# Two-layer hybrid step with retention, pooling, attention and gated feed-forward blocks

A Trainium2 kernel in Tile, and a series of changes to it. Each change is traced through the code, then its result is given.

The kernel carries nine 128-token tiles, one prompt tile and eight sample tiles, through retention with pooling, a feed-forward block, attention and a second feed-forward block. Activations sit in `O`, their transposed hi/lo halves and the weight units sit in `RR` and `M2`, and `mm3` adds three products per hi/lo pair in PSUM banks. `Ada` units compute the modulation from `w_ada` and, after the first sixteen, are slipped between projections through `hook()`. ScalarE and VectorE evacuate and split, GpSimd does small powers and stores, and DMAs bring most weights through `RAW`. Buffers are column ranges reused by hand, and Tile derives the waits between conflicting accesses to them from the order in which the code writes the accesses.

## The inputs

The reference program's inputs, by name, type and shape:

~~~text
x_prompt: float32 [1, 128, 1024]
x_sample: float32 [1, 1024, 1024]
state_ret: float32 [1, 1, 2, 4, 128, 256]
cache_k: float32 [1, 1, 256, 2, 128]
cache_v: float32 [1, 1, 256, 2, 128]
c: float32 [1, 1024]
c_ctx: float32 [1024]
w_ada: float32 [2, 1024, 6144]
b_ada: float32 [2, 6144]
norm_gain: float32 [2, 4, 1024]
w_ffn_in: float32 [2, 1024, 5632]
w_ffn_out: float32 [2, 2816, 1024]
w_in_even: float32 [1, 1024, 3584]
ret_decay_logit: float32 [1, 2, 4]
ret_gn_gain: float32 [1, 1024]
pool_w: float32 [1, 4, 128, 128]
pool_scale: float32 [1, 512]
w_out_even: float32 [1, 1536, 1024]
w_qkv: float32 [1, 1024, 1536]
q_norm_gain: float32 [1, 128]
k_norm_gain: float32 [1, 128]
w_o: float32 [1, 1024, 1024]
~~~

## The kernel

This version passes the check below.

~~~python
import math
from contextlib import ExitStack
import numpy as np
import concourse.bass as bass
import concourse.tile as tile
from concourse import mybir
from concourse._compat import with_exitstack
F32 = mybir.dt.float32
F32R = mybir.dt.float32r
ACTF = mybir.ActivationFunctionType
ALU = mybir.AluOpType
AX = mybir.AxisListType
D = 1024
KD = 8
NT = 9
NG = 3
GT = 384
EPS = 1e-6
DFF = 2816
NPAIR = 11
SCALE = 128.0 ** -0.5
WIN = (2, 4, 8, 16)
UPAD = 1176
C_ID, C_COL, C_RAT, C_SET, C_ROPE = 0, 128, 132, 196, 708
C_ALL = 708 + 2048
def shape_constants():
    p = np.arange(128, dtype=np.float32)[:, None]
    n = np.arange(128, dtype=np.float32)[None, :]
    c = np.zeros((128, C_ALL), np.float32)
    c[:, C_ID:C_ID + 128] = np.eye(128, dtype=np.float32)
    c[:, C_COL:C_COL + 4] = np.concatenate([p + 1, 128 - p, 127 - p, p], axis=1)
    i = np.arange(8)
    for g, w in enumerate(WIN):
        h = w // 2
        c[:, C_RAT + 16 * g:C_RAT + 16 * g + 8] = (w / np.minimum(w, i + h)).astype(np.float32)
        c[:, C_RAT + 16 * g + 8:C_RAT + 16 * g + 16] = (w / np.minimum(w, 8 - i + h)).astype(np.float32)
    c[:, C_SET:C_SET + 128] = np.maximum(n - p, 0)
    c[:, C_SET + 128:C_SET + 256] = np.maximum(p - n, 0)
    c[:, C_SET + 256:C_SET + 384] = n >= p
    c[:, C_SET + 384:C_SET + 512] = p >= n
    fr = (np.float32(10000.0) ** (-np.arange(32, dtype=np.float32) / np.float32(32.0))).astype(np.float32)
    for t in range(8):
        tok = np.arange(128) + 128 * t
        for half, pos in enumerate((tok // 64, tok % 64)):
            ang = pos.astype(np.float32)[:, None] * fr[None, :]
            co, si = np.cos(ang), np.sin(ang)
            b = C_ROPE + 256 * t + 64 * half
            c[:, b:b + 32] = co
            c[:, b + 32:b + 64] = co
            c[:, b + 128:b + 160] = si
            c[:, b + 160:b + 192] = -si
    return c
@with_exitstack
def hybrid_step_kernel(ctx: ExitStack, tc: tile.TileContext, a: dict, outs: list):
    nc = tc.nc
    y_prompt, y_sample, new_state, new_ck, new_cv = outs
    cst = a["consts"]
    base = ctx.enter_context(tc.tile_pool(name="base", bufs=1))
    psp = ctx.enter_context(tc.tile_pool(name="psp", bufs=1, space=bass.MemoryType.PSUM))
    drp = ctx.enter_context(tc.tile_pool(name="drp", bufs=1, space=bass.MemoryType.DRAM))
    RR = base.tile([128, 26624], F32R, name="RR")
    O = base.tile([128, KD, NT * 128], F32, name="O")
    RAW = base.tile([128, 2, 1024], F32, name="RAW")
    XGT = base.tile([128, 5248], F32, name="XGT")
    XG, T = XGT[:, 0:4096], XGT[:, 4096:5248]
    CT = base.tile([128, 196], F32, name="CT")
    CV = base.tile([128, 64], F32, name="CV")
    modT = base.tile([128, 2, 48, 2], F32, name="modT")
    SC = base.tile([128, 4, KD, 2], F32, name="SC")
    SM = base.tile([128, 64], F32, name="SM")
    PW = base.tile([128, 96], F32, name="PW")
    PS = psp.tile([128, 4096], F32, name="PS")
    pool1, pool2 = {}, {}
    def open_mid1(dt):
        if pool1:
            pool1.pop("cm").__exit__(None, None, None)
        cm = tc.tile_pool(name=f"mid1{dt == F32R}", bufs=1, side="left", reuse_waits="tile")
        pool1["cm"] = cm
        return cm.__enter__().tile([128, 5120], dt, name=f"MID1{dt == F32R}")
    def open_mid2(dt):
        if pool2:
            pool2.pop("cm").__exit__(None, None, None)
        cm = tc.tile_pool(name=f"mid2{dt == F32R}", bufs=1, side="right", reuse_waits="tile")
        pool2["cm"] = cm
        return cm.__enter__().tile([128, 4096], dt, name=f"MID2{dt == F32R}")
    M1 = open_mid1(F32)
    M2 = open_mid2(F32)
    ident = CT[:, C_ID:C_ID + 128]
    nhalf = PW[:, 56:64]
    def bank(i, n=1):
        return PS[:, i * 512:(i + n) * 512]
    def h_hi(g):
        return RR[:, g * 6144:g * 6144 + 3072].rearrange("p (k t) -> p k t", k=KD)
    def h_lo(g):
        return RR[:, g * 6144 + 3072:g * 6144 + 6144].rearrange("p (k t) -> p k t", k=KD)
    def h_unit(u):
        b = RR[:, u * 2048:(u + 1) * 2048]
        return b[:, 0:1024], b[:, 1024:2048]
    mid2r = {}
    def w_unit(i):
        if i < 4:
            b = RR[:, 18432 + i * 2048:18432 + (i + 1) * 2048]
        else:
            b = mid2r["t"][:, (i - 4) * 2048:(i - 3) * 2048]
        return b[:, 0:1024], b[:, 1024:2048]
    def w_pair(i):
        b = RR[:, 18432 + i * 2048:18432 + (i + 2) * 2048]
        return (b[:, 0:2048].rearrange("p (k f) -> p k f", k=KD),
                b[:, 2048:4096].rearrange("p (k f) -> p k f", k=KD))
    def tok(t):
        return O[:, :, t * 128:(t + 1) * 128]
    ring = {"raw": 0, "sm": 0, "t": 0, "raws": [RAW[:, 0], RAW[:, 1]]}
    def sm(n=1):
        i = ring["sm"]
        if i + n > 64:
            i = 0
        ring["sm"] = i + n
        return SM[:, i:i + n]
    def raw():
        rs = ring["raws"]
        ring["raw"] += 1
        return rs[ring["raw"] % len(rs)]
    def split(hi, lo, src):
        nc.scalar.copy(hi, src)
        nc.vector.tensor_sub(lo, src, hi)
    def load_unit(src, hl, k=None):
        r = raw()
        hi, lo = hl
        if k:
            nc.sync.dma_start(out=r.rearrange("p (k f) -> p k f", k=k), in_=src)
        else:
            nc.sync.dma_start(out=r, in_=src)
        split(hi, lo, r)
    def load_pair(src, hl):
        hi, lo = hl
        for s in range(2):
            load_unit(src[:, 4 * s:4 * s + 4], (hi[:, 4 * s:4 * s + 4].rearrange("p k f -> p (k f)"),
                                               lo[:, 4 * s:4 * s + 4].rearrange("p k f -> p (k f)")), k=4)
    def mm3(out, items, first=True, last=True):
        n = 3 * len(items)
        c = 0
        for lh, ll, rh, rl in items:
            for x, y in ((lh, rh), (lh, rl), (ll, rh)):
                nc.tensor.matmul(out=out, lhsT=x, rhs=y, start=(first and c == 0), stop=(last and c == n - 1))
                c += 1
    def rstd_of(ss, n, w=1):
        r = sm(w)
        nc.gpsimd.tensor_scalar(r, ss, 1.0 / n, EPS, op0=ALU.mult, op1=ALU.add)
        nc.gpsimd.tensor_tensor(r, r, nhalf[:, 0:w], op=ALU.pow)
        return r
    def ttmp():
        i = ring["t"]
        ring["t"] = (i + 1) % 3
        return T[:, i * 384:(i + 1) * 384]
    x_scr = [[drp.tile([128, D], F32, name=f"x{s}_{t}") for t in range(NT)] for s in range(3)]
    g_scr = [[[drp.tile([1, D], F32, name=f"g{l}_{s}_{k}") for k in range(2)] for s in range(2)] for l in range(2)]
    def x_in(t):
        return a["x_prompt"][0] if t == 0 else a["x_sample"][0, (t - 1) * 128:t * 128, :]
    def x_out(t):
        return y_prompt[0] if t == 0 else y_sample[0, (t - 1) * 128:t * 128, :]
    XB = [XG[:, 0:1024], XG[:, 1024:2048]]
    GB = [XG[:, 2048:3072], XG[:, 3072:4096]]
    def load_gates(l, s):
        for k in range(2):
            nc.sync.dma_start(out=GB[k], in_=g_scr[l][s][k][0:1, :].broadcast_to([128, D]))
    def chain(t, src, xs, xd, junk, last=False):
        xb = XB[t % 2]
        nc.sync.dma_start(out=xb, in_=xs)
        ot = tok(t)
        ss = sm()
        if len(src.shape) == 2:
            src = src.rearrange("p (k f) -> p k f", k=KD)
        nc.scalar.activation(junk, src, ACTF.Square, accum_out=ss)
        r = rstd_of(ss, D)
        g = GB[0 if t == 0 else 1].rearrange("p (k f) -> p k f", k=KD)
        x3 = xb.rearrange("p (k f) -> p k f", k=KD)
        nc.vector.scalar_tensor_tensor(ot, src, r, g, op0=ALU.mult, op1=ALU.mult)
        nc.vector.tensor_add(x3, ot, x3)
        nc.gpsimd.dma_start(out=xd, in_=xb)
        if last:
            return
        s2 = sm()
        nc.scalar.activation(ot, x3, ACTF.Square, accum_out=s2)
        r2 = rstd_of(s2, D)
        nc.vector.tensor_scalar(ot, x3, r2, None, op0=ALU.mult)
    def hstage(g, sub, banks):
        l, second = divmod(sub, 2)
        shp = 24 if second else 0
        for k in range(KD):
            ps = bank(banks[k % len(banks)])[:, 0:GT]
            for j in range(3):
                nc.tensor.transpose(ps[:, j * 128:(j + 1) * 128], O[:, k, (3 * g + j) * 128:(3 * g + j + 1) * 128], ident)
            tm = ttmp()
            for kind, c0, c1 in (((0, 0, 128), (1, 128, 384)) if g == 0 else ((1, 0, 384),)):
                nc.scalar.activation(tm[:, c0:c1], ps[:, c0:c1], ACTF.Identity,
                                     bias=modT[:, l, shp + k, kind:kind + 1], scale=SC[:, sub, k, kind:kind + 1])
            nc.vector.tensor_copy(h_hi(g)[:, k], tm)
            nc.vector.tensor_sub(h_lo(g)[:, k], tm, h_hi(g)[:, k])
    class Ada:
        def __init__(self, l, i, bufs, brow, grow, cl, bk):
            self.l, self.i, self.bufs, self.brow, self.grow, self.cl, self.bk = l, i, bufs, brow, grow, cl, bk
            self.n = 0
        def unit(self):
            l, i, n = self.l, self.i, self.n
            k, half = divmod(n, 2)
            if n == 0:
                for kind in range(2):
                    nc.sync.dma_start(
                        out=self.brow.rearrange("(j r) c -> j r c", r=32)[:, kind, :],
                        in_=a["b_ada"][l, i * 2048:(i + 1) * 2048].rearrange("(j c) -> j c", c=512))
                if i:
                    j0 = 0 if i == 1 else 2
                    for kind in range(2):
                        nc.sync.dma_start(
                            out=self.grow.rearrange("(j r) c -> j r c", r=32)[j0:j0 + 2, kind, :],
                            in_=a["norm_gain"][l, 2 * i - 1].rearrange("(j c) -> j c", c=512))
            b = self.bufs[n % len(self.bufs)]
            c0 = i * 2048 + half * 1024
            nc.sync.dma_start(out=b, in_=a["w_ada"][l, k * 128:(k + 1) * 128, c0:c0 + 1024])
            ps = bank(self.bk)
            for jj in range(2):
                j = 2 * half + jj
                nc.tensor.matmul(out=ps[32 * j:32 * j + 32, :], lhsT=self.cl[:, k], rhs=b[:, jj * 512:(jj + 1) * 512],
                                 start=(k == 0), stop=(k == KD - 1), tile_position=(0, 32 * j))
            self.n += 1
            if self.n == 16:
                self.finish()
        def finish(self):
            l, i = self.l, self.i
            ps = bank(self.bk)
            nc.vector.tensor_add(self.brow, ps, self.brow)
            if i:
                j0 = 0 if i == 1 else 2
                nc.vector.tensor_mul(self.grow, self.brow, self.grow)
                for kind in range(2):
                    nc.gpsimd.dma_start(
                        out=g_scr[l][i - 1][kind][0].rearrange("(j c) -> j c", c=512),
                        in_=self.grow.rearrange("(j r) c -> j r c", r=32)[j0:j0 + 2, kind, :])
            for c in range(4):
                nc.tensor.transpose(ps[:, c * 128:(c + 1) * 128], self.brow[:, c * 128:(c + 1) * 128], ident)
            nc.vector.tensor_copy(
                modT[:, l, 16 * i:16 * i + 16].rearrange("p (j c) kind -> p c j kind", c=4),
                ps.rearrange("p (c j r) -> p c j r", c=4, r=32)[:, :, :, 0:2])
            if i == 0:
                s, p = 2 * l, 8
            elif i == 2:
                s, p = 2 * l + 1, 32
            else:
                return
            nc.vector.scalar_tensor_tensor(
                SC[:, s], modT[:, l, p:p + 8], 1.0,
                CV[:, 16 + 8 * s:24 + 8 * s].unsqueeze(2).to_broadcast([128, KD, 2]), op0=ALU.add, op1=ALU.mult)
    w_in = a["w_in_even"][0].rearrange("(k p) f -> p k f", p=128)
    nc.vector.memset(nhalf, -0.5)
    stg = M1[:, 0:128]
    nc.vector.memset(stg, 0.0)
    rows = [(0, a["c_ctx"].rearrange("(k p) -> k p", p=128)), (8, a["c"][0].rearrange("(k p) -> k p", p=128))]
    for s in range(4):
        rows.append((16 + 8 * s, a["norm_gain"][s // 2, 2 * (s % 2)].rearrange("(k p) -> k p", p=128)))
    rows.append((48, a["ret_gn_gain"][0].rearrange("(k p) -> k p", p=128)))
    rows.append((56, a["pool_scale"][0].rearrange("(k p) -> k p", p=128)))
    for r0, src in rows:
        nc.sync.dma_start(out=stg[r0:r0 + src.shape[0], :], in_=src)
    nc.sync.dma_start(out=CT, in_=cst[:, 0:196])
    cl = XG[:, 2816:3072].rearrange("p (k r) -> p k r", k=KD)
    nc.gpsimd.memset(XG[:, 2816:3072], 0.0)
    brow0, grow0 = M1[:, 640:1152], M1[:, 640:1152]
    nc.gpsimd.memset(brow0, 0.0)
    ps = bank(7)
    nc.tensor.transpose(ps[:, 0:128], stg, ident)
    nc.vector.tensor_copy(CV, ps[:, 0:64])
    nc.scalar.activation(cl[:, :, 0:2], CV[:, 0:16].rearrange("p (kind k) -> p k kind", kind=2), ACTF.Silu)
    def x_tile(t):
        xb = XB[t % 2]
        nc.sync.dma_start(out=xb, in_=x_in(t))
        s2 = sm()
        x3 = xb.rearrange("p (k f) -> p k f", k=KD)
        nc.scalar.activation(tok(t), x3, ACTF.Square, accum_out=s2)
        r2 = rstd_of(s2, D)
        nc.vector.tensor_scalar(tok(t), x3, r2, None, op0=ALU.mult)
    def head_cols(h):
        return (128 * h, 512 + 128 * h, 1024 + 256 * h, 2048 + 256 * h)
    for t in range(3):
        x_tile(t)
    ada = Ada(0, 0, [M1[:, 1152 + 1024 * i:2176 + 1024 * i] for i in range(3)], brow0, grow0, cl, 2)
    for _ in range(16):
        ada.unit()
    hc = head_cols(0)
    load_unit(w_in[:, :, hc[0]:hc[0] + 128], w_unit(0), k=8)
    load_unit(w_in[:, :, hc[1]:hc[1] + 128], w_unit(1), k=8)
    hstage(0, 0, [3, 4, 5, 6])
    for t in range(3, NT):
        x_tile(t)
    load_pair(w_in[:, :, hc[2]:hc[2] + 256], w_pair(2))
    lg = PW[:, 0:8]
    ex = PW[:, 8:32]
    t8 = [PW[:, 32 + 8 * i:40 + 8 * i] for i in range(3)]
    nc.sync.dma_start(out=lg, in_=a["ret_decay_logit"][0].rearrange("d h -> (d h)").unsqueeze(0).broadcast_to([128, 8]))
    ebase = PW[:, 64:88]
    nc.vector.memset(ebase, math.e)
    nc.vector.tensor_scalar(t8[0], lg, -1.0, None, op0=ALU.mult)
    nc.vector.tensor_tensor(t8[0], t8[0], lg, op=ALU.min)
    nc.gpsimd.tensor_tensor(t8[0], ebase[:, 0:8], t8[0], op=ALU.pow)
    nc.vector.tensor_scalar(t8[1], t8[0], 2.0, None, op0=ALU.add)
    nc.vector.reciprocal(t8[1], t8[1])
    nc.vector.tensor_mul(t8[0], t8[0], t8[1])
    nc.vector.tensor_mul(t8[1], t8[0], t8[0])
    nc.vector.tensor_scalar(t8[2], t8[1], 1.0 / 17, 1.0 / 15, op0=ALU.mult, op1=ALU.add)
    for m in (13, 11, 9, 7, 5, 3, 1):
        nc.vector.tensor_mul(t8[2], t8[2], t8[1])
        nc.vector.tensor_scalar(t8[2], t8[2], 1.0 / m, None, op0=ALU.add)
    nc.vector.tensor_mul(t8[2], t8[2], t8[0])
    nc.vector.tensor_scalar(lg, lg, 0.0, None, op0=ALU.min)
    nc.vector.scalar_tensor_tensor(lg, t8[2], -2.0, lg, op0=ALU.mult, op1=ALU.add)
    for i, (d, c) in enumerate(((0, 0), (1, 1), (0, 2), (1, 3))):
        nc.vector.tensor_scalar(ex[:, 4 * i:4 * i + 4], lg[:, 4 * d:4 * d + 4], CT[:, C_COL + c:C_COL + c + 1], None, op0=ALU.mult)
    nc.vector.tensor_scalar(ex[:, 16:24], lg, 128.0, None, op0=ALU.mult)
    nc.gpsimd.tensor_tensor(ex, ebase, ex, op=ALU.pow)
    nc.vector.tensor_scalar(ex[:, 0:8], ex[:, 0:8], SCALE, None, op0=ALU.mult)
    xi_f, xi_b, ze_f, ze_b = (lambda h: ex[:, h:h + 1], lambda h: ex[:, 4 + h:5 + h],
                              lambda h: ex[:, 8 + h:9 + h], lambda h: ex[:, 12 + h:13 + h])
    g_f, g_b = (lambda h: ex[:, 16 + h:17 + h], lambda h: ex[:, 20 + h:21 + h])
    msk = [XG[:, 2304 + 128 * h:2432 + 128 * h] for h in range(4)]
    cset = M1[:, 4224:4736]
    e2 = M1[:, 4736:4864]
    nc.sync.dma_start(out=cset, in_=cst[:, C_SET:C_SET + 512])
    for h in range(4):
        nc.scalar.activation(msk[h], cset[:, 0:128], ACTF.Exp, scale=lg[:, h:h + 1])
        nc.vector.scalar_tensor_tensor(msk[h], msk[h], SCALE, cset[:, 256:384], op0=ALU.mult, op1=ALU.mult)
        nc.scalar.activation(e2, cset[:, 128:256], ACTF.Exp, scale=lg[:, 4 + h:5 + h])
        nc.vector.scalar_tensor_tensor(e2, e2, SCALE, cset[:, 384:512], op0=ALU.mult, op1=ALU.mult)
        nc.vector.tensor_add(msk[h], msk[h], e2)
    for g in range(1, NG):
        hstage(g, 0, [3, 4, 5, 6])
    adabufs = O[:, 2:6].rearrange("p k t -> p (k t)")
    brow = adabufs[:, 3072:3584]
    grow = adabufs[:, 3584:4096]
    adaq = []
    def hook(n=1):
        for _ in range(n):
            if not adaq:
                return
            adaq[0].unit()
            if adaq[0].n == 16:
                adaq.pop(0)
    pbank = {"n": 0, "banks": [0, 1]}
    def pb():
        pbank["n"] += 1
        return bank(pbank["banks"][pbank["n"] % len(pbank["banks"])])
    def proj_T(slot, evac):
        hi, lo = (x.rearrange("p (k f) -> p k f", k=KD) for x in w_unit(slot))
        for g in range(NG):
            ps = pb()[:, 0:GT]
            mm3(ps, [(hi[:, k], lo[:, k], h_hi(g)[:, k], h_lo(g)[:, k]) for k in range(KD)])
            evac(g, ps)
            hook()
    def proj_N(wp, evac):
        hi, lo = wp
        for t in range(NT):
            g, j = divmod(t, 3)
            ps = pb()[:, 0:256]
            js = slice(j * 128, (j + 1) * 128)
            mm3(ps, [(h_hi(g)[:, k, js], h_lo(g)[:, k, js], hi[:, k], lo[:, k]) for k in range(KD)])
            evac(t, ps)
            hook()
    vb = M1[:, 0:2304].rearrange("p (t e) -> p t e", t=NT)
    kfb = M1[:, 2304:2816].rearrange("p (b d m) -> p b d m", b=2, d=2)
    sgb = XG[:, 0:2304].rearrange("p (t e) -> p t e", t=NT)
    yst = [XG[:, 3072 + 256 * i:3328 + 256 * i] for i in range(2)]
    ynb = [XG[:, 3584 + 256 * i:3840 + 256 * i] for i in range(2)]
    stb = [T[:, 128 * i:128 * i + 128] for i in range(2)]
    ust = T[:, 256:768]
    ST = M2.rearrange("p (c d e) -> p c d e", c=8, d=2)
    def qk_of(h):
        if h % 2 == 0:
            return M1[:, 2816:5120].rearrange("p (x t) -> p x t", x=2)
        return O[:, 6:8, :]
    def retention(h):
        qk = qk_of(h)
        T_, U_, SCb, YI, CR = bank(3), bank(4), bank(5), bank(6), bank(7)
        nc.sync.dma_start(out=ST[:, 0, 0], in_=a["state_ret"][0, 0, 0, h])
        nc.sync.dma_start(out=ST[:, 7, 1], in_=a["state_ret"][0, 0, 1, h])
        for t in range(NT):
            c = t - 1
            kp = T_[:, 0:128]
            nc.tensor.transpose(kp, qk[:, 1, t * 128:(t + 1) * 128], ident)
            kf, kb = kfb[:, t % 2, 0], kfb[:, t % 2, 1]
            if t < 8:
                nc.scalar.activation(kf, kp, ACTF.Identity, scale=ze_f(h))
                nc.tensor.matmul(out=U_[:, 0:256], lhsT=kf, rhs=vb[:, t], start=True, stop=True)
            if t != 1:
                nc.vector.tensor_scalar(kb, kp, ze_b(h), None, op0=ALU.mult)
                nc.tensor.matmul(out=U_[:, 256:512], lhsT=kb, rhs=vb[:, t], start=True, stop=True)
            if t == 0:
                nc.vector.tensor_copy(ust, U_)
                for d in range(2):
                    nc.gpsimd.dma_start(out=new_state[0, 0, d, h], in_=ust[:, 256 * d:256 * d + 256])
                continue
            if c < 7:
                nc.vector.scalar_tensor_tensor(ST[:, c + 1, 0], ST[:, c, 0], g_f(h), U_[:, 0:256], op0=ALU.mult, op1=ALU.add)
            if c > 0:
                nc.scalar.copy(ST[:, c - 1, 1], U_[:, 256:512])
        for c in range(6, -1, -1):
            nc.vector.scalar_tensor_tensor(ST[:, c, 1], ST[:, c + 1, 1], g_b(h), ST[:, c, 1], op0=ALU.mult, op1=ALU.add)
        for t in range(NT):
            c = t - 1
            qT, kT = qk[:, 0, t * 128:(t + 1) * 128], qk[:, 1, t * 128:(t + 1) * 128]
            sp = SCb[:, 0:128]
            nc.tensor.matmul(out=sp, lhsT=kT, rhs=qT, start=True, stop=True)
            st = stb[t % 2]
            nc.vector.tensor_mul(st, sp, msk[h])
            yi = YI[:, 0:256]
            nc.tensor.matmul(out=yi, lhsT=st, rhs=vb[:, t], start=True, stop=True)
            y = yst[t % 2]
            if t:
                nc.tensor.matmul(out=CR, lhsT=qT, rhs=ST[:, c].rearrange("p d e -> p (d e)"), start=True, stop=True)
                nc.scalar.copy(y, yi)
                nc.vector.scalar_tensor_tensor(y, CR[:, 0:256], xi_f(h), y, op0=ALU.mult, op1=ALU.add)
                nc.vector.scalar_tensor_tensor(y, CR[:, 256:512], xi_b(h), y, op0=ALU.mult, op1=ALU.add)
            else:
                nc.scalar.copy(y, yi)
            bs = sm(6)
            mv = sm(2)
            nc.vector.bn_stats(bs, y)
            nc.vector.bn_aggr(mv, bs)
            r = rstd_of(mv[:, 1:2], 1.0)
            yn = ynb[t % 2]
            nc.vector.scalar_tensor_tensor(yn, y, mv[:, 0:1], sgb[:, t], op0=ALU.subtract, op1=ALU.mult)
            nc.scalar.activation(yn, yn, ACTF.Identity, scale=r)
            tp = T_[:, 0:256]
            for e in range(2):
                nc.tensor.transpose(tp[:, e * 128:(e + 1) * 128], yn[:, e * 128:(e + 1) * 128], ident)
            for e in range(2):
                nc.vector.tensor_scalar(O[:, 2 * h + e, t * 128:(t + 1) * 128], tp[:, e * 128:(e + 1) * 128],
                                        CV[:, 48 + 2 * h + e:49 + 2 * h + e], None, op0=ALU.mult)
    def u_cols(j):
        return w_in[:, :, 3072 + 128 * j:3200 + 128 * j]
    for h in range(4):
        A, B = (0, 2) if h % 2 == 0 else (2, 0)
        hc = head_cols(h)
        if h == 0:
            nc.gpsimd.memset(adabufs[:, 3072:4096], 0.0)
            for i in (1, 2):
                adaq.append(Ada(0, i, [adabufs[:, 1024 * s:1024 * s + 1024] for s in range(3)], brow, grow, cl, 2))
        if h == 2:
            pbank["banks"] = [0, 1, 2]
        qk = qk_of(h)
        def ev_q(g, ps, x, qk=qk):
            nc.scalar.copy(qk[:, x, g * GT:(g + 1) * GT], ps)
        proj_T(A, lambda g, ps: ev_q(g, ps, 0))
        proj_T(A + 1, lambda g, ps: ev_q(g, ps, 1))
        load_pair(w_in[:, :, hc[3]:hc[3] + 256], w_pair(A))
        proj_N(w_pair(B), lambda t, ps: nc.vector.tensor_copy(vb[:, t], ps))
        if h < 3:
            nh = head_cols(h + 1)
            load_unit(w_in[:, :, nh[0]:nh[0] + 128], w_unit(B), k=8)
            load_unit(w_in[:, :, nh[1]:nh[1] + 128], w_unit(B + 1), k=8)
        else:
            load_unit(u_cols(3), w_unit(B), k=8)
            load_unit(u_cols(2), w_unit(B + 1), k=8)
        proj_N(w_pair(A), lambda t, ps: nc.scalar.activation(sgb[:, t], ps, ACTF.Silu))
        if h < 3:
            load_pair(w_in[:, :, nh[2]:nh[2] + 256], w_pair(A))
        else:
            load_unit(u_cols(1), w_unit(A), k=8)
            load_unit(u_cols(0), w_unit(A + 1), k=8)
        retention(h)
    ub = M1[:, 416:416 + 4 * UPAD].rearrange("p (j t) -> p j t", j=4)
    wout = a["w_out_even"][0].rearrange("(k p) f -> k p f", p=128)
    for n, j in enumerate((3, 2, 1, 0)):
        u = ub[:, j]
        for z in (0, 136, 1168):
            nc.gpsimd.memset(u[:, z:z + 8], 0.0)
        def ev_u(g, ps, u=u):
            if g == 0:
                nc.scalar.copy(u[:, 8:136], ps[:, 0:128])
                nc.scalar.copy(u[:, 144:400], ps[:, 128:384])
            else:
                nc.scalar.copy(u[:, 16 + g * GT:16 + (g + 1) * GT], ps)
        proj_T(n, ev_u)
    mid2r["t"] = None
    for n, j in enumerate((3, 2, 1, 0)):
        u = ub[:, j]
        w = WIN[j]
        hw = w // 2
        s = XG[:, UPAD * (n % 2):UPAD * (n % 2) + UPAD]
        src, step = u, 1
        m = UPAD
        while step < w:
            m -= step
            nc.vector.tensor_add(s[:, 0:m], src[:, 0:m], src[:, step:m + step])
            src = s
            step *= 2
        d = s[:, 0:UPAD]
        for p0, r0 in ((8, 0), (144, 0), (128, 8), (1160, 8)):
            nc.gpsimd.tensor_mul(d[:, p0 - hw:p0 - hw + 8], d[:, p0 - hw:p0 - hw + 8],
                                 CT[:, C_RAT + 16 * j + r0:C_RAT + 16 * j + r0 + 8])
        nc.vector.scalar_tensor_tensor(u[:, 8:1168], d[:, 8 - hw:1168 - hw], 1.0 / w, u[:, 8:1168],
                                       op0=ALU.mult, op1=ALU.subtract)
        pw = XG[:, 2944 + 128 * (n % 2):3072 + 128 * (n % 2)]
        nc.sync.dma_start(out=pw, in_=a["pool_w"][0, j])
        sc = CV[:, 56 + j:57 + j]
        pbs = [pb(), pb(), pb()]
        for (p0, nn, o0), ps in zip(((8, 128, 0), (144, 512, 128), (656, 512, 640)), pbs):
            nc.tensor.matmul(out=ps[:, 0:nn], lhsT=pw, rhs=u[:, p0:p0 + nn], start=True, stop=True)
        for (p0, nn, o0), ps in zip(((8, 128, 0), (144, 512, 128), (656, 512, 640)), pbs):
            nc.scalar.activation(u[:, o0:o0 + nn], ps[:, 0:nn], ACTF.Identity, scale=sc)
    def out_proj(units, order, late, srcs, xs, xd, sub, split_bufs, after_weights):
        def do_split(t):
            res = {}
            for (ap, k0, n), (hi, lo) in zip(srcs(t), split_bufs(t)):
                hi, lo = (x.rearrange("p (k t) -> p k t", k=n) for x in (hi, lo))
                split(hi, lo, ap)
                for k in range(n):
                    res[k0 + k] = (hi[:, k], lo[:, k])
            return res
        def mms(t, cs, ks, first, last):
            for half in range(2):
                ps = bank(2 * (t % 2) + half)
                hs = slice(half * 512, half * 512 + 512)
                mm3(ps, [cs[k] + (units[k][0][:, hs], units[k][1][:, hs]) for k in ks], first, last)
        def fin(t):
            chain(t, bank(2 * (t % 2), 2), xs(t), xd(t), tok(t))
        for t in range(NT - 2):
            cs = do_split(t)
            mms(t, cs, order, True, True)
            fin(t)
        c7, c8 = do_split(NT - 2), do_split(NT - 1)
        mms(NT - 2, c7, late, True, False)
        mms(NT - 1, c8, late, True, False)
        after_weights((0, 1, 2))
        rest = [k for k in order if k not in late]
        mms(NT - 2, c7, rest, False, True)
        after_weights((3,))
        fin(NT - 2)
        hstage(0, sub, [6, 7])
        mms(NT - 1, c8, rest, False, True)
        fin(NT - 1)
        hstage(1, sub, [6, 7])
    ffn_w = {}
    def ffn_units(l, p, which):
        wi = a["w_ffn_in"][l].rearrange("(k p) f -> p k f", p=128)
        for i in which:
            if i < 4:
                f = 2 * p + i // 2
                c0 = (DFF if i % 2 else 0) + f * 128
                load_unit(wi[:, :, c0:c0 + 128], w_unit(i), k=8)
            else:
                f = 2 * p + i - 4
                load_unit(a["w_ffn_out"][l, f * 128:(f + 1) * 128, :], w_unit(i))
    units = {}
    for i, k in enumerate((0, 1, 2)):
        units[k] = w_unit(i)
    for i, k in enumerate((3, 4, 5, 6, 7, 11, 10, 9, 8)):
        units[k] = h_unit(i)
    order = [0, 1, 2, 3, 4, 5, 6, 7, 11, 10, 9, 8]
    M2 = open_mid2(F32R)
    mid2r["t"] = M2
    for k in order:
        load_unit(wout[k], units[k])
    load_gates(0, 0)
    def cat_bufs(t):
        r = w_unit(3) if t % 2 else w_unit(4)
        b = M2[:, 2048 + 1024 * (t % 2):3072 + 1024 * (t % 2)]
        return [r, (b[:, 0:512], b[:, 512:1024])]
    out_proj(units, order, [0, 1, 2, 3, 4, 5],
             lambda t: [(tok(t), 0, 8), (ub[:, :, t * 128:(t + 1) * 128], 8, 4)],
             x_in, lambda t: x_scr[0][t], 1, cat_bufs, lambda w: ffn_units(0, 0, w))
    def ffn(l, nxt_mid, xs, xd, prefetch, next_sub, after):
        ring["raws"] = [RAW[:, 0], RAW[:, 1]]
        Gr = nxt_mid
        gt = lambda g, f: (Gr[:, (2 * g + f) * 768:(2 * g + f) * 768 + 384], Gr[:, (2 * g + f) * 768 + 384:(2 * g + f) * 768 + 768])
        abank = {"n": 0}
        def A(p, g):
            for f in range(2):
                pss = []
                for ab in range(2):
                    hi, lo = (x.rearrange("p (k f) -> p k f", k=KD) for x in w_unit(2 * f + ab))
                    ps = bank(ab if abank["n"] % 2 == 0 else 2 + ab)[:, 0:GT]
                    mm3(ps, [(hi[:, k], lo[:, k], h_hi(g)[:, k], h_lo(g)[:, k]) for k in range(KD)])
                    pss.append(ps)
                abank["n"] += 1
                tm = ttmp()
                nc.scalar.activation(tm, pss[0], ACTF.Silu)
                nc.vector.tensor_mul(tm, tm, pss[1])
                hi, lo = gt(g, f)
                split(hi, lo, tm)
        def B(p, g):
            for j in range(3):
                t = 3 * g + j
                for half in range(2):
                    ps = bank(4 + half)
                    items = []
                    for f in range(2):
                        gh, gl = gt(g, f)
                        wh, wl = w_unit(4 + f)
                        js, hs = slice(j * 128, j * 128 + 128), slice(half * 512, half * 512 + 512)
                        items.append((gh[:, js], gl[:, js], wh[:, hs], wl[:, hs]))
                    mm3(ps, items)
                    dst = O[:, 4 * half:4 * half + 4, t * 128:(t + 1) * 128]
                    p3 = ps.rearrange("p (k f) -> p k f", k=4)
                    if p == 0:
                        nc.scalar.copy(dst, p3)
                    else:
                        nc.vector.tensor_add(dst, p3, dst)
                hook()
        def fin(g):
            for j in range(3):
                t = 3 * g + j
                junk = RR[:, g * 6144:g * 6144 + 1024].rearrange("p (k f) -> p k f", k=KD)
                chain(t, tok(t), xs(t), xd(t), junk, last=next_sub is None)
        for p in range(NPAIR):
            ffn_units(l, p, (4, 5) if p == 0 else range(6))
            lastp = p == NPAIR - 1
            if lastp:
                load_gates(l, 1)
            A(p, 0)
            if p == 0:
                hstage(2, 2 * l + 1, [6, 7])
            A(p, 1)
            B(p, 0)
            if lastp:
                fin(0)
            A(p, 2)
            if lastp and prefetch:
                prefetch()
            B(p, 1)
            if lastp:
                fin(1)
                if next_sub is not None:
                    hstage(0, next_sub, [6, 7])
            B(p, 2)
            if lastp:
                fin(2)
                if next_sub is not None:
                    hstage(1, next_sub, [6, 7])
                    hstage(2, next_sub, [6, 7])
    M1 = open_mid1(F32R)
    adabufs = XG[:, 0:2048]
    brow, grow = XG[:, 2048:2560], XG[:, 2560:3072]
    cl2 = XG[:, 3072:3328].rearrange("p (k r) -> p k r", k=KD)
    def start_ada1():
        nc.gpsimd.memset(XG[:, 2048:3328], 0.0)
        nc.scalar.activation(cl2[:, :, 0:2], CV[:, 0:16].rearrange("p (kind k) -> p k kind", kind=2), ACTF.Silu)
        for i in range(3):
            adaq.append(Ada(1, i, [XG[:, 0:1024], XG[:, 1024:2048]], brow, grow, cl2, 6))
    start_ada1()
    wqkv = a["w_qkv"][0].rearrange("(k p) f -> p k f", p=128)
    blocks = [("v", 1280), (0, 0), ("k", 1024), (1, 256), (2, 512), (3, 768)]
    def load_blk(i):
        load_pair(wqkv[:, :, blocks[i][1]:blocks[i][1] + 256], w_pair(2 * (i % 2)))
    ffn(0, M1, lambda t: x_scr[0][t], lambda t: x_scr[1][t], lambda: (load_blk(0), load_blk(1)), 2, None)
    rope = XG[:, 0:2048].rearrange("p (t x) -> p t x", t=8)
    vctx = XG[:, 2048:2304]
    qnb = [XG[:, 2304 + 256 * i:2560 + 256 * i] for i in range(3)]
    rab = [XG[:, 3072 + 512 * i:3584 + 512 * i] for i in range(2)]
    kctx = T[:, 0:256]
    GQ = T[:, 512:768]
    jnk = [T[:, 256 + 128 * i:384 + 128 * i] for i in range(2)]
    VH = M2[:, 0:2048].rearrange("p (t e) -> p t e", t=8)
    VL = M2[:, 2048:4096].rearrange("p (t e) -> p t e", t=8)
    KR = M1.rearrange("p (v x s) -> p v x s", v=2, x=2)
    nc.sync.dma_start(out=GQ[:, 0:128], in_=a["q_norm_gain"][0].unsqueeze(0).broadcast_to([128, 128]))
    nc.sync.dma_start(out=GQ[:, 128:256], in_=a["k_norm_gain"][0].unsqueeze(0).broadcast_to([128, 128]))
    nc.sync.dma_start(out=XG[:, 0:2048], in_=cst[:, C_ROPE:C_ROPE + 2048])
    n_qn = 0
    for bi, (kind, c0) in enumerate(blocks):
        hi, lo = w_pair(2 * (bi % 2))
        for t in range(NT):
            g, j = divmod(t, 3)
            js = slice(j * 128, (j + 1) * 128)
            ps = bank((bi * NT + t) % 4)[:, 0:256]
            mm3(ps, [(h_hi(g)[:, k, js], h_lo(g)[:, k, js], hi[:, k], lo[:, k]) for k in range(KD)])
            if kind == "v":
                if t == 0:
                    nc.scalar.copy(vctx, ps)
                    nc.gpsimd.dma_start(out=new_cv[0, 0].rearrange("t v d -> t (v d)"), in_=vctx)
                else:
                    split(VH[:, t - 1], VL[:, t - 1], ps)
                continue
            ss = sm(2)
            for e in range(2):
                nc.scalar.activation(jnk[e], ps[:, e * 128:(e + 1) * 128], ACTF.Square, accum_out=ss[:, e:e + 1])
            r = rstd_of(ss, 128, 2)
            n_qn += 1
            qn = qnb[n_qn % 3]
            gain = GQ[:, 128:256] if kind == "k" else GQ[:, 0:128]
            for e in range(2):
                nc.vector.scalar_tensor_tensor(qn[:, e * 128:(e + 1) * 128], ps[:, e * 128:(e + 1) * 128], r[:, e:e + 1],
                                               gain, op0=ALU.mult, op1=ALU.mult)
            if t == 0:
                if kind == "k":
                    nc.gpsimd.dma_start(out=new_ck[0, 0].rearrange("t v d -> t (v d)"), in_=qn)
            else:
                ra, rb = rab[n_qn % 2][:, 0:256], rab[n_qn % 2][:, 256:512]
                v3 = lambda x: x.rearrange("p (h d) -> p h d", h=2)
                tb = rope[:, t - 1]
                nc.vector.tensor_mul(v3(ra), v3(qn), tb[:, 0:128].unsqueeze(1).to_broadcast([128, 2, 128]))
                nc.gpsimd.tensor_mul(v3(rb), v3(qn), tb[:, 128:256].unsqueeze(1).to_broadcast([128, 2, 128]))
                v4 = lambda x: x.rearrange("p (q x i) -> p q x i", q=4, x=2)
                nc.vector.tensor_add(v4(qn)[:, :, 0], v4(ra)[:, :, 0], v4(rb)[:, :, 1])
                nc.vector.tensor_add(v4(qn)[:, :, 1], v4(ra)[:, :, 1], v4(rb)[:, :, 0])
            tp = bank(6 + n_qn % 2)[:, 0:256]
            for e in range(2):
                nc.tensor.transpose(tp[:, e * 128:(e + 1) * 128], qn[:, e * 128:(e + 1) * 128], ident)
            tp3 = tp.rearrange("p (h s) -> p h s", h=2)
            if kind == "k":
                if t == 0:
                    nc.scalar.copy(kctx, tp)
                else:
                    cs = slice(256 + (t - 1) * 128, 256 + t * 128)
                    split(KR[:, :, 0, cs], KR[:, :, 1, cs], tp3)
            else:
                nc.scalar.copy(O[:, 2 * kind:2 * kind + 2, t * 128:(t + 1) * 128], tp3)
        if bi + 2 < len(blocks):
            load_blk(bi + 2)
    CVH = RR[:, 18432 + 4096:18432 + 4608].rearrange("p (t e) -> p t e", t=2)
    CVL = RR[:, 18432 + 4608:18432 + 5120].rearrange("p (t e) -> p t e", t=2)
    qsb = [(RR[:, 18432 + 6144 + 512 * i:18432 + 6400 + 512 * i].rearrange("p (h s) -> p h s", h=2),
            RR[:, 18432 + 6400 + 512 * i:18432 + 6656 + 512 * i].rearrange("p (h s) -> p h s", h=2)) for i in range(2)]
    ckst = XG[:, 0:512].rearrange("p (t e) -> p t e", t=2)
    cvst = XG[:, 512:1024].rearrange("p (t e) -> p t e", t=2)
    nc.sync.dma_start(out=ckst, in_=a["cache_k"][0, 0].rearrange("(t p) v d -> p t (v d)", p=128))
    nc.sync.dma_start(out=cvst, in_=a["cache_v"][0, 0].rearrange("(t p) v d -> p t (v d)", p=128))
    split(CVH, CVL, cvst)
    for t in range(2):
        tp = bank(6 + t)[:, 0:256]
        for e in range(2):
            nc.tensor.transpose(tp[:, e * 128:(e + 1) * 128], ckst[:, t, e * 128:(e + 1) * 128], ident)
        cs = slice(t * 128, (t + 1) * 128)
        split(KR[:, :, 0, cs], KR[:, :, 1, cs], tp.rearrange("p (h s) -> p h s", h=2))
    units = {}
    for i, k in enumerate((0, 1)):
        units[k] = w_unit(i)
    for i, k in enumerate((2, 3, 4, 5, 6, 7)):
        units[k] = h_unit(3 + i)
    for k in range(8):
        load_unit(a["w_o"][0, k * 128:(k + 1) * 128, :], units[k])
    for v in range(2):
        sp = bank(v)
        for i in range(4):
            nc.tensor.matmul(out=sp[:, i * 128:(i + 1) * 128], lhsT=O[:, 4 * v + i, 0:128], rhs=kctx[:, v * 128:(v + 1) * 128],
                             start=True, stop=True)
        mx = sm(4)
        nc.vector.reduce_max(mx, sp.rearrange("p (i s) -> p i s", i=4), axis=AX.X)
        nm = sm(4)
        nc.vector.tensor_scalar(nm, mx, -SCALE, None, op0=ALU.mult)
        su = sm(4)
        pp = XG[:, 2560 + 512 * v:3072 + 512 * v]
        for i in range(4):
            nc.scalar.activation(pp[:, i * 128:(i + 1) * 128], sp[:, i * 128:(i + 1) * 128], ACTF.Exp,
                                 bias=nm[:, i:i + 1], scale=SCALE, accum_out=su[:, i:i + 1])
        rs = sm(4)
        nc.vector.reciprocal(rs, su)
        for i in range(4):
            nc.vector.tensor_scalar(pp[:, i * 128:(i + 1) * 128], pp[:, i * 128:(i + 1) * 128], rs[:, i:i + 1], None, op0=ALU.mult)
        tp = bank(5 + v)
        for i in range(4):
            nc.tensor.transpose(tp[:, i * 128:(i + 1) * 128], pp[:, i * 128:(i + 1) * 128], ident)
        nc.scalar.copy(pp, tp)
        op = bank(7)
        nc.tensor.matmul(out=op, lhsT=vctx[:, v * 128:(v + 1) * 128], rhs=pp, start=True, stop=True)
        nc.scalar.copy(O[:, 4 * v:4 * v + 4, 0:128], op.rearrange("p (i s) -> p i s", i=4))
    P = [XGT[:, 1280 * i:1280 * (i + 1)] for i in range(4)]
    pairs = [(t, hp) for t in range(1, NT) for hp in range(4)]
    st = {"p": 0, "u": 0}
    def scores(n):
        t, hp = pairs[n]
        v = hp // 2
        qh, ql = qsb[n % 2]
        split(qh, ql, O[:, 2 * hp:2 * hp + 2, t * 128:(t + 1) * 128])
        for e in range(2):
            for c0, w in (((0, 512), (512, 512), (1024, 256)) if e == 0 else ((0, 256), (256, 512), (768, 512))):
                mm3(PS[:, 1280 * e + c0:1280 * e + c0 + w],
                    [(qh[:, e], ql[:, e], KR[:, v, 0, c0:c0 + w], KR[:, v, 1, c0:c0 + w])])
        res = []
        for e in range(2):
            sp = PS[:, 1280 * e:1280 * e + 1280]
            mx, nm, su, rs = sm(), sm(), sm(), sm()
            nc.vector.reduce_max(mx, sp, axis=AX.X)
            nc.vector.tensor_scalar(nm, mx, -SCALE, None, op0=ALU.mult)
            p = P[st["p"] % 4]
            st["p"] += 1
            nc.scalar.activation(p, sp, ACTF.Exp, bias=nm, scale=SCALE, accum_out=su)
            nc.vector.reciprocal(rs, su)
            if e == 0:
                nc.vector.tensor_scalar(p, p, rs, None, op0=ALU.mult)
            else:
                nc.scalar.activation(p, p, ACTF.Identity, scale=rs)
            res.append(p)
        return res
    def values(n, ps2):
        t, hp = pairs[n]
        v = hp // 2
        op = bank(7)[:, 0:256]
        for u in range(5):
            tp = bank(5 + u % 2)
            for jj in range(2):
                for e in range(2):
                    c = (2 * jj + e) * 128
                    j = 2 * u + jj
                    nc.tensor.transpose(tp[:, c:c + 128], ps2[e][:, j * 128:(j + 1) * 128], ident)
            b = RR[:, 1024 * (st["u"] % 6):1024 * (st["u"] % 6) + 1024]
            st["u"] += 1
            ph, pl = b[:, 0:512], b[:, 512:1024]
            split(ph, pl, tp)
            for jj in range(2):
                j = 2 * u + jj
                vs = slice(v * 128, (v + 1) * 128)
                lh, ll = (CVH[:, j, vs], CVL[:, j, vs]) if j < 2 else (VH[:, j - 2, vs], VL[:, j - 2, vs])
                mm3(op, [(lh, ll, ph[:, jj * 256:jj * 256 + 256], pl[:, jj * 256:jj * 256 + 256])], j == 0, j == 9)
        nc.scalar.copy(O[:, 2 * hp:2 * hp + 2, t * 128:(t + 1) * 128], op.rearrange("p (h s) -> p h s", h=2))
    prev = None
    for n in range(len(pairs)):
        cur = scores(n)
        if prev is not None:
            values(n - 1, prev)
        prev = cur
    values(len(pairs) - 1, prev)
    load_gates(1, 0)
    out_proj(units, [0, 1, 2, 3, 4, 5, 6, 7], [0, 1, 2, 3, 4], lambda t: [(tok(t), 0, 8)],
             lambda t: x_scr[1][t], lambda t: x_scr[2][t], 3,
             lambda t: [w_unit(3) if t % 2 else w_unit(4)], lambda w: ffn_units(1, 0, w))
    ffn(1, M1, lambda t: x_scr[2][t], x_out, None, None, None)
    pool1.pop("cm").__exit__(None, None, None)
    pool2.pop("cm").__exit__(None, None, None)
_INS = ["x_prompt", "x_sample", "state_ret", "cache_k", "cache_v", "c", "c_ctx", "w_ada", "b_ada", "norm_gain",
        "w_ffn_in", "w_ffn_out", "w_in_even", "ret_decay_logit", "ret_gn_gain", "pool_w", "pool_scale",
        "w_out_even", "w_qkv", "q_norm_gain", "k_norm_gain", "w_o"]
_OUTS = [(1, 128, 1024), (1, 1024, 1024), (1, 1, 2, 4, 128, 256), (1, 1, 128, 2, 128), (1, 1, 128, 2, 128)]
def kernel(**inputs):
    import concourse.bacc as _bacc
    from concourse.bass_utils import run_bass_kernel_spmd as _run
    nc = _bacc.Bacc("TRN2", target_bir_lowering=False, num_devices=1)
    arrays, aps = {}, {}
    for name in _INS + ["consts"]:
        arr = shape_constants() if name == "consts" else np.ascontiguousarray(inputs[name])
        arrays[f"in_{name}_dram"] = arr
        aps[name] = nc.dram_tensor(f"in_{name}_dram", arr.shape, mybir.dt.from_np(arr.dtype), kind="ExternalInput").ap()
    outs = []
    for i, shape in enumerate(_OUTS):
        outs.append(nc.dram_tensor(f"out_{i}_dram", shape, F32, kind="ExternalOutput").ap())
    with tile.TileContext(nc) as tc:
        hybrid_step_kernel(tc, aps, outs)
    r = _run(nc, [arrays], core_ids=[0])
    return tuple(r.results[0][f"out_{i}_dram"] for i in range(len(_OUTS)))
~~~

## The check

Each version is built for the chip and then run in the instruction-level simulator with its race detector on. The run must end, and the outputs must be finite and agree with the reference within bounds. A version can fail by a data race (a PSUM bank conflict among them), a semaphore race, a deadlock, NaN or inf, wrong values, a read of memory that it has not written, or a refusal by the build. The simulator fills memory that was never written with NaN and refuses most reads of bytes that still belong to an earlier tile. Tile gives a tile its slot at its first write; tiles of one tag take their slots in the order in which the code first writes them, while other ready work may be reordered; a deadlock over slots is found when the kernel is built.

## Change 1, to the kernel above

~~~diff
--- before.py
+++ after.py
@@ -560,7 +560,7 @@
         load_unit(wout[k], units[k])
     load_gates(0, 0)
     def cat_bufs(t):
-        r = w_unit(3) if t % 2 else w_unit(4)
+        r = w_unit(3) if t % 2 == 0 else w_unit(4)
         b = M2[:, 2048 + 1024 * (t % 2):3072 + 1024 * (t % 2)]
         return [r, (b[:, 0:512], b[:, 512:1024])]
     out_proj(units, order, [0, 1, 2, 3, 4, 5],
~~~

The change swaps the parity in `cat_bufs`, so even tiles of the first `out_proj` split into `w_unit(3)` and odd tiles into `w_unit(4)`. Two things are to be checked: whether `after_weights((3,))` writes `w_unit(3)` only after every read of the split held there, and whether the split in `w_unit(4)` is fully read before `ffn_units` loads unit 4.

`after_weights((3,))` stands between `mms(NT - 2, c7, rest, False, True)` and `mms(NT - 1, c8, rest, False, True)`. With NT = 9, tile 8 takes the even branch, so its chunks 0 to 7 lie in `w_unit(3)`, columns 24576 to 26623 of `RR`. Since `late` is `[0, 1, 2, 3, 4, 5]`, `rest` is `[6, 7, 11, 10, 9, 8]`, and chunks 6 and 7 of tile 8 are still unread when `ffn_units(0, 0, (3,))` splits feed-forward weights over those columns. Tile keeps the written order: late matmuls, weight write, remaining matmuls. The last pass therefore multiplies feed-forward weights by `units[6]` and `units[7]`.

`w_unit(4)` is `M2[:, 0:2048]` and holds tile 7's split. Both passes over `c7` are written inside `out_proj`, while unit 4 is first loaded inside `ffn`, which is called afterwards. That place holds.

Every access is ordered, so nothing races. Banks 0 and 1 hold wrong sums for tile 8, and `fin(NT - 1)` carries them into `x_scr[0][8]`: sample tokens 896 to 1023 get wrong values.

Verdict: it gives wrong values.

Result: the version gave wrong values.

~~~text
output 0 (1, 128, 1024): relative error 1.526e-06 (under 2e-2 is asked for); farthest at (0, 93, 480): -0.8932399153709412 for -0.8932653665542603
output 1 (1, 1024, 1024): relative error 7.988e-02 (under 2e-2 is asked for); farthest at (0, 1014, 993): 5.155613422393799 for 2.7009449005126953
output 2 (1, 1, 2, 4, 128, 256): relative error 1.014e-06 (under 2e-2 is asked for); farthest at (0, 0, 0, 3, 84, 28): -40.39498519897461 for -40.39509582519531
output 3 (1, 1, 128, 2, 128): relative error 1.043e-06 (under 2e-2 is asked for); farthest at (0, 0, 51, 1, 22): 3.0397462844848633 for 3.0397393703460693
output 4 (1, 1, 128, 2, 128): relative error 1.051e-06 (under 2e-2 is asked for); farthest at (0, 0, 71, 0, 111): -3.3469812870025635 for -3.346975088119507
~~~

## Change 2, to the kernel above

~~~diff
--- before.py
+++ after.py
@@ -764,59 +764,78 @@
     P = [XGT[:, 1280 * i:1280 * (i + 1)] for i in range(4)]
     pairs = [(t, hp) for t in range(1, NT) for hp in range(4)]
     st = {"p": 0, "u": 0}
-    def scores(n):
+    smx = {}
+    def q_split(n):
         t, hp = pairs[n]
-        v = hp // 2
         qh, ql = qsb[n % 2]
-        split(qh, ql, O[:, 2 * hp:2 * hp + 2, t * 128:(t + 1) * 128])
-        for e in range(2):
-            for c0, w in (((0, 512), (512, 512), (1024, 256)) if e == 0 else ((0, 256), (256, 512), (768, 512))):
-                mm3(PS[:, 1280 * e + c0:1280 * e + c0 + w],
-                    [(qh[:, e], ql[:, e], KR[:, v, 0, c0:c0 + w], KR[:, v, 1, c0:c0 + w])])
-        res = []
-        for e in range(2):
-            sp = PS[:, 1280 * e:1280 * e + 1280]
-            mx, nm, su, rs = sm(), sm(), sm(), sm()
-            nc.vector.reduce_max(mx, sp, axis=AX.X)
-            nc.vector.tensor_scalar(nm, mx, -SCALE, None, op0=ALU.mult)
-            p = P[st["p"] % 4]
-            st["p"] += 1
-            nc.scalar.activation(p, sp, ACTF.Exp, bias=nm, scale=SCALE, accum_out=su)
-            nc.vector.reciprocal(rs, su)
-            if e == 0:
-                nc.vector.tensor_scalar(p, p, rs, None, op0=ALU.mult)
-            else:
-                nc.scalar.activation(p, p, ACTF.Identity, scale=rs)
-            res.append(p)
-        return res
-    def values(n, ps2):
+        src = O[:, 2 * hp:2 * hp + 2, t * 128:(t + 1) * 128]
+        nc.gpsimd.tensor_copy(qh, src)
+        nc.gpsimd.tensor_sub(ql, src, qh)
+    def scores(n, e):
+        v = pairs[n][1] // 2
+        qh, ql = qsb[n % 2]
+        for c0, w in (((0, 512), (512, 512), (1024, 256)) if e == 0 else ((0, 256), (256, 512), (768, 512))):
+            mm3(PS[:, 1280 * e + c0:1280 * e + c0 + w],
+                [(qh[:, e], ql[:, e], KR[:, v, 0, c0:c0 + w], KR[:, v, 1, c0:c0 + w])])
+        sp = PS[:, 1280 * e:1280 * e + 1280]
+        mx, nm, su, rs = sm(), sm(), sm(), sm()
+        nc.vector.reduce_max(mx, sp, axis=AX.X)
+        nc.vector.tensor_scalar(nm, mx, -SCALE, None, op0=ALU.mult)
+        p = P[(2 * n + e) % 4]
+        nc.scalar.activation(p, sp, ACTF.Exp, bias=nm, scale=SCALE, accum_out=su)
+        nc.vector.reciprocal(rs, su)
+        if e == 0:
+            nc.vector.tensor_scalar(p, p, rs, None, op0=ALU.mult)
+        else:
+            nc.scalar.activation(p, p, ACTF.Identity, scale=rs)
+        smx[n, e] = p
+    pts = {}
+    def p_trans(n, u):
+        tp = bank(5 + u % 2)
+        for jj in range(2):
+            for e in range(2):
+                c = (2 * jj + e) * 128
+                j = 2 * u + jj
+                nc.tensor.transpose(tp[:, c:c + 128], smx[n, e][:, j * 128:(j + 1) * 128], ident)
+        b = RR[:, 1024 * (st["u"] % 6):1024 * (st["u"] % 6) + 1024]
+        st["u"] += 1
+        split(b[:, 0:512], b[:, 512:1024], tp)
+        pts[n, u] = b
+    def values(n, u):
         t, hp = pairs[n]
         v = hp // 2
         op = bank(7)[:, 0:256]
-        for u in range(5):
-            tp = bank(5 + u % 2)
-            for jj in range(2):
-                for e in range(2):
-                    c = (2 * jj + e) * 128
-                    j = 2 * u + jj
-                    nc.tensor.transpose(tp[:, c:c + 128], ps2[e][:, j * 128:(j + 1) * 128], ident)
-            b = RR[:, 1024 * (st["u"] % 6):1024 * (st["u"] % 6) + 1024]
-            st["u"] += 1
-            ph, pl = b[:, 0:512], b[:, 512:1024]
-            split(ph, pl, tp)
-            for jj in range(2):
-                j = 2 * u + jj
-                vs = slice(v * 128, (v + 1) * 128)
-                lh, ll = (CVH[:, j, vs], CVL[:, j, vs]) if j < 2 else (VH[:, j - 2, vs], VL[:, j - 2, vs])
-                mm3(op, [(lh, ll, ph[:, jj * 256:jj * 256 + 256], pl[:, jj * 256:jj * 256 + 256])], j == 0, j == 9)
-        nc.scalar.copy(O[:, 2 * hp:2 * hp + 2, t * 128:(t + 1) * 128], op.rearrange("p (h s) -> p h s", h=2))
-    prev = None
+        b = pts.pop((n, u))
+        ph, pl = b[:, 0:512], b[:, 512:1024]
+        for jj in range(2):
+            j = 2 * u + jj
+            vs = slice(v * 128, (v + 1) * 128)
+            lh, ll = (CVH[:, j, vs], CVL[:, j, vs]) if j < 2 else (VH[:, j - 2, vs], VL[:, j - 2, vs])
+            mm3(op, [(lh, ll, ph[:, jj * 256:jj * 256 + 256], pl[:, jj * 256:jj * 256 + 256])], j == 0, j == 9)
+        if u == 4:
+            nc.scalar.copy(O[:, 2 * hp:2 * hp + 2, t * 128:(t + 1) * 128], op.rearrange("p (h s) -> p h s", h=2))
+    q_split(0)
+    q_split(1)
+    scores(0, 0)
+    scores(0, 1)
     for n in range(len(pairs)):
-        cur = scores(n)
-        if prev is not None:
-            values(n - 1, prev)
-        prev = cur
-    values(len(pairs) - 1, prev)
+        nxt = n + 1 < len(pairs)
+        if n + 2 < len(pairs):
+            q_split(n + 2)
+        p_trans(n, 0)
+        p_trans(n, 1)
+        if nxt:
+            scores(n + 1, 0)
+        values(n, 0)
+        p_trans(n, 2)
+        values(n, 1)
+        p_trans(n, 3)
+        if nxt:
+            scores(n + 1, 1)
+        values(n, 2)
+        p_trans(n, 4)
+        values(n, 3)
+        values(n, 4)
     load_gates(1, 0)
     out_proj(units, [0, 1, 2, 3, 4, 5, 6, 7], [0, 1, 2, 3, 4], lambda t: [(tok(t), 0, 8)],
              lambda t: x_scr[1][t], lambda t: x_scr[2][t], 3,
~~~

The change splits attention into `q_split`, `scores`, `p_trans` and `values` steps, interleaves neighbouring pairs, and moves the query split to `nc.gpsimd`. Two things are to be checked: whether `q_split(n + 2)` overwrites `qsb[n % 2]` only after both `scores(n, e)` calls have read it, and whether each `P` buffer and `RR` block keeps its contents until its last `p_trans` or `values` read.

`q_split(n + 2)` opens iteration n and writes `qsb[n % 2]`. Both `scores(n, e)` calls are written earlier: before the loop for n = 0, otherwise in iteration n - 1. Tile therefore holds the GpSimd copy until their matmuls have read the old split. Its source, the `O` block of pair n + 2, is replaced within the loop only by `values(n + 2, 4)`. Source and destination are both SBUF, which matters because the Trainium skill's GPSIMD page gives that engine no PSUM access.

`P[(2 * n + e) % 4]` alternates two buffers per pair, so `scores(n + 1, e)` reuses those of pair n - 1, last read by `p_trans(n - 1, 4)` in the iteration before. `p_trans` runs at most two `RR` blocks ahead of `values`, and a block returns only after six, so each is read before it is rewritten.

Bank 7 keeps one accumulation open from `values(n, 0)` to `values(n, 4)`. Meanwhile `p_trans` writes banks 5 and 6 and `scores` writes columns 0 to 2559, banks 0 to 4. By the skill's PSUM page, a starting matmul clears only its own bank's bits, so the sum survives.

Verdict: it passes the check.

Result: the version passed the check.

## Change 3, on top of change 2

~~~diff
--- before.py
+++ after.py
@@ -289,9 +289,6 @@
     load_unit(w_in[:, :, hc[0]:hc[0] + 128], w_unit(0), k=8)
     load_unit(w_in[:, :, hc[1]:hc[1] + 128], w_unit(1), k=8)
     hstage(0, 0, [3, 4, 5, 6])
-    for t in range(3, NT):
-        x_tile(t)
-    load_pair(w_in[:, :, hc[2]:hc[2] + 256], w_pair(2))
     lg = PW[:, 0:8]
     ex = PW[:, 8:32]
     t8 = [PW[:, 32 + 8 * i:40 + 8 * i] for i in range(3)]
@@ -330,8 +327,6 @@
         nc.scalar.activation(e2, cset[:, 128:256], ACTF.Exp, scale=lg[:, 4 + h:5 + h])
         nc.vector.scalar_tensor_tensor(e2, e2, SCALE, cset[:, 384:512], op0=ALU.mult, op1=ALU.mult)
         nc.vector.tensor_add(msk[h], msk[h], e2)
-    for g in range(1, NG):
-        hstage(g, 0, [3, 4, 5, 6])
     adabufs = O[:, 2:6].rearrange("p k t -> p (k t)")
     brow = adabufs[:, 3072:3584]
     grow = adabufs[:, 3584:4096]
@@ -347,9 +342,9 @@
     def pb():
         pbank["n"] += 1
         return bank(pbank["banks"][pbank["n"] % len(pbank["banks"])])
-    def proj_T(slot, evac):
+    def proj_T(slot, evac, gs=range(NG)):
         hi, lo = (x.rearrange("p (k f) -> p k f", k=KD) for x in w_unit(slot))
-        for g in range(NG):
+        for g in gs:
             ps = pb()[:, 0:GT]
             mm3(ps, [(hi[:, k], lo[:, k], h_hi(g)[:, k], h_lo(g)[:, k]) for k in range(KD)])
             evac(g, ps)
@@ -438,17 +433,27 @@
     for h in range(4):
         A, B = (0, 2) if h % 2 == 0 else (2, 0)
         hc = head_cols(h)
-        if h == 0:
-            nc.gpsimd.memset(adabufs[:, 3072:4096], 0.0)
-            for i in (1, 2):
-                adaq.append(Ada(0, i, [adabufs[:, 1024 * s:1024 * s + 1024] for s in range(3)], brow, grow, cl, 2))
         if h == 2:
             pbank["banks"] = [0, 1, 2]
         qk = qk_of(h)
         def ev_q(g, ps, x, qk=qk):
             nc.scalar.copy(qk[:, x, g * GT:(g + 1) * GT], ps)
-        proj_T(A, lambda g, ps: ev_q(g, ps, 0))
-        proj_T(A + 1, lambda g, ps: ev_q(g, ps, 1))
+        if h == 0:
+            for g in range(NG):
+                if g:
+                    for t in range(3 * g, 3 * g + 3):
+                        x_tile(t)
+                    if g == 1:
+                        load_pair(w_in[:, :, hc[2]:hc[2] + 256], w_pair(2))
+                    hstage(g, 0, [3, 4, 5, 6])
+                proj_T(A, lambda g, ps: ev_q(g, ps, 0), (g,))
+                proj_T(A + 1, lambda g, ps: ev_q(g, ps, 1), (g,))
+            nc.gpsimd.memset(adabufs[:, 3072:4096], 0.0)
+            for i in (1, 2):
+                adaq.append(Ada(0, i, [adabufs[:, 1024 * s:1024 * s + 1024] for s in range(3)], brow, grow, cl, 2))
+        else:
+            proj_T(A, lambda g, ps: ev_q(g, ps, 0))
+            proj_T(A + 1, lambda g, ps: ev_q(g, ps, 1))
         load_pair(w_in[:, :, hc[3]:hc[3] + 256], w_pair(A))
         proj_N(w_pair(B), lambda t, ps: nc.vector.tensor_copy(vb[:, t], ps))
         if h < 3:
@@ -664,6 +669,7 @@
     nc.sync.dma_start(out=GQ[:, 128:256], in_=a["k_norm_gain"][0].unsqueeze(0).broadcast_to([128, 128]))
     nc.sync.dma_start(out=XG[:, 0:2048], in_=cst[:, C_ROPE:C_ROPE + 2048])
     n_qn = 0
+    pend = []
     for bi, (kind, c0) in enumerate(blocks):
         hi, lo = w_pair(2 * (bi % 2))
         for t in range(NT):
@@ -671,6 +677,8 @@
             js = slice(j * 128, (j + 1) * 128)
             ps = bank((bi * NT + t) % 4)[:, 0:256]
             mm3(ps, [(h_hi(g)[:, k, js], h_lo(g)[:, k, js], hi[:, k], lo[:, k]) for k in range(KD)])
+            if len(pend) > 1:
+                pend.pop(0)()
             if kind == "v":
                 if t == 0:
                     nc.scalar.copy(vctx, ps)
@@ -700,20 +708,24 @@
                 v4 = lambda x: x.rearrange("p (q x i) -> p q x i", q=4, x=2)
                 nc.vector.tensor_add(v4(qn)[:, :, 0], v4(ra)[:, :, 0], v4(rb)[:, :, 1])
                 nc.vector.tensor_add(v4(qn)[:, :, 1], v4(ra)[:, :, 1], v4(rb)[:, :, 0])
-            tp = bank(6 + n_qn % 2)[:, 0:256]
-            for e in range(2):
-                nc.tensor.transpose(tp[:, e * 128:(e + 1) * 128], qn[:, e * 128:(e + 1) * 128], ident)
-            tp3 = tp.rearrange("p (h s) -> p h s", h=2)
-            if kind == "k":
-                if t == 0:
-                    nc.scalar.copy(kctx, tp)
+            def tail(qn=qn, kind=kind, t=t, n=n_qn):
+                tp = bank(6 + n % 2)[:, 0:256]
+                for e in range(2):
+                    nc.tensor.transpose(tp[:, e * 128:(e + 1) * 128], qn[:, e * 128:(e + 1) * 128], ident)
+                tp3 = tp.rearrange("p (h s) -> p h s", h=2)
+                if kind == "k":
+                    if t == 0:
+                        nc.scalar.copy(kctx, tp)
+                    else:
+                        cs = slice(256 + (t - 1) * 128, 256 + t * 128)
+                        split(KR[:, :, 0, cs], KR[:, :, 1, cs], tp3)
                 else:
-                    cs = slice(256 + (t - 1) * 128, 256 + t * 128)
-                    split(KR[:, :, 0, cs], KR[:, :, 1, cs], tp3)
-            else:
-                nc.scalar.copy(O[:, 2 * kind:2 * kind + 2, t * 128:(t + 1) * 128], tp3)
+                    nc.scalar.copy(O[:, 2 * kind:2 * kind + 2, t * 128:(t + 1) * 128], tp3)
+            pend.append(tail)
         if bi + 2 < len(blocks):
             load_blk(bi + 2)
+    for f in pend:
+        f()
     CVH = RR[:, 18432 + 4096:18432 + 4608].rearrange("p (t e) -> p t e", t=2)
     CVL = RR[:, 18432 + 4608:18432 + 5120].rearrange("p (t e) -> p t e", t=2)
     qsb = [(RR[:, 18432 + 6144 + 512 * i:18432 + 6400 + 512 * i].rearrange("p (h s) -> p h s", h=2),
~~~

The change interleaves `x_tile`, `hstage` and head 0's first projections by group, queues the `Ada` work after them, and defers the q/k transposes through `pend`. Two things are to be checked: whether all queued `Ada` units finish with `adabufs` before `retention(1)` writes those columns of `O`, and whether each `tail` reads its `qnb` buffer before reuse and runs before `KR`, `kctx` or `O` is consumed.

Two `Ada` objects of 16 units queue 32 units, one taken per `hook()`. They are appended after head 0's last `hstage`, the last reader of what `x_tile` left in planes 2 to 5 of `O`, where `adabufs` lies; the grouped `proj_T` calls before that find `adaq` empty. Head 0's two `proj_N` calls give 18 hooks, head 1's two `proj_T` calls give 6, and head 1's first `proj_N` gives 9, so unit 32 falls at t = 7 of that call. `retention(1)`, which writes planes 2 and 3, is written later. Until then `retention(0)` uses planes 0 and 1, head 1's `qk` uses 6 and 7, and bank 2 serves `Ada` alone until h == 2.

The five non-`v` blocks make 45 tails. `len(pend) > 1` first holds at the third, so tail i runs in `qn` step i + 2, ahead of the rewrite of its `qnb` buffer in step i + 3. The closure's defaults fix `qn`, `kind`, `t` and `n`. The loop runs 43 tails and `for f in pend:` runs the last two, before the attention code that reads `KR`, `kctx` and `O`.

Verdict: it passes the check.

Result: the version passed the check.

## Change 4, on top of change 3

~~~diff
--- before.py
+++ after.py
@@ -327,6 +327,8 @@
         nc.scalar.activation(e2, cset[:, 128:256], ACTF.Exp, scale=lg[:, 4 + h:5 + h])
         nc.vector.scalar_tensor_tensor(e2, e2, SCALE, cset[:, 384:512], op0=ALU.mult, op1=ALU.mult)
         nc.vector.tensor_add(msk[h], msk[h], e2)
+    for g in range(1, NG):
+        hstage(g, 0, [3, 4, 5, 6])
     adabufs = O[:, 2:6].rearrange("p k t -> p (k t)")
     brow = adabufs[:, 3072:3584]
     grow = adabufs[:, 3584:4096]
~~~

The change adds a loop calling `hstage` for groups 1 and 2 after the mask setup, while the calls inside head 0's group loop remain. Two things are to be checked: whether the columns of `O` that the added `hstage` calls transpose have been written by `x_tile` at that point, and whether `h_hi(g)` and `h_lo(g)` hold the right values when `proj_T` reads them.

`for t in range(3):` is the only `x_tile` loop ahead of the mask setup, and `tok(t)` puts those tiles in `O[:, :, 0:384]`. In the version it starts from, tiles 3 to 8 are produced inside head 0's `for g in range(NG):`, which stands after the added lines. The added `hstage(1, 0, ...)` transposes `O[:, k, 384:768]` at once. No earlier line writes those columns, so the simulator still holds NaN there. Three transposes fill `ps`, all 384 columns of it, with NaN, and the `ACTF.Identity` activation over columns 0 to 384 then reads a wholly NaN slice of `PS`. Group 1 with k = 0 meets this first; group 2 would meet the same.

`h_hi(1)` and `h_lo(1)` would be rewritten by the `hstage` inside head 0's loop, after `x_tile` 3 to 5 and before `proj_T` reads group 1; group 2 follows the same order. The second place holds.

What the added calls leave in `h_hi` and `h_lo` would thus be overwritten before any projection reads it. Under the check the non-finite values in `PS` end the version.

Verdict: it produces NaN or inf.

Result: the version produced NaN or inf.

~~~text
NonfiniteError: PS_73 has 49152 nan elements, 100%
~~~
